# A change to a kernel

A Trainium2 kernel in raw Bass. Each change is traced through the code before it is run; then its result is given, and at the end why.

## The inputs

From the reference program:

~~~python
D_MODEL = 1024
BATCH = 1
SEQ = 256
DEPTH = 2
CHUNK = 64
Q_BLOCK = 128
N_A_LAYERS = DEPTH // 2
N_B_LAYERS = DEPTH - N_A_LAYERS
SSM_GROUP = 16
SSM_GROUPS = D_MODEL // SSM_GROUP
SSM_STATE = 64
DT_MIN = 0.001
DT_MAX = 0.1
N_HEADS = 16
QK_NOPE_DIM = 64
QK_ROPE_DIM = 32
V_HEAD_DIM = 64
Q_LORA_RANK = 256
KV_LORA_RANK = 256
ROPE_THETA = 10000.0
ATTN_SCALE = 1.0 / math.sqrt(QK_NOPE_DIM + QK_ROPE_DIM)
D_FF = ((8 * D_MODEL + 3 * 256 - 1) // (3 * 256)) * 256
EPS = 1e-6
HEAD_DIM = 64
MEM_LEN = 256
MEM_HEADS = 4
MEM_W = MEM_HEADS * HEAD_DIM
MIX_W = D_MODEL
BR_W = MIX_W - MEM_W
A_HEADS = BR_W // HEAD_DIM
B_HEADS = BR_W // (2 * HEAD_DIM)
LORA_W = 64
LORA_A = 64
N_A = DEPTH // 2
N_B = DEPTH - N_A
A_SHIFT = 3 * BR_W + LORA_W + LORA_A
A_IN = A_SHIFT + BR_W + 2 * MEM_W
B_IN = 2 * BR_W + 2 * MEM_W
NORM_EPS = 1e-6
LNX_EPS = 64e-5
_drawn_inputs = setup_inputs
def setup_inputs(seed=0):
    out = dict(first_inputs(seed))
    for name, value in second_inputs(seed + 1).items():
        if name != "x":
            out[name + "_2"] = value
    return out
def setup_inputs(seed=0):
    import zlib
    import numpy as np
    out = dict(_drawn_inputs(seed))
    spreads = {}
    factors = {'norm1_g': 7.839,
     'norm2_g': 2.709,
     's5_lam_re': 200.0,
     's5_b_glu': 8.0,
     'kv_ada_b': 3.423,
     'kv_norm_g': 8.0,
     'kv_a_norm_g': 8.0,
     'k_nope_norm_g': 8.0,
     'k_rope_norm_g': 8.0,
     'mla_q_norm_g': 8.0,
     'mla_q_nope_norm_g': 8.0,
     'mla_q_rope_norm_g': 8.0,
     'mem_norm_2': 8.0,
     'a_lnx_b_2': 22.008,
     'b_lam_k1_2': 25.53,
     'post_norm_2': 2.799,
     'a_w2_2': 8.0,
     'a_a0_2': 8.0,
     'a_a2_2': 3.308,
     'a_k_k_2': 8.0,
     'a_k_a_2': 8.0,
     'a_r_k_2': 2.908,
     'a_lnx_w_2': 8.0,
     'kv_norm_2': 8.0,
     'b_lam_q2_2': 2.921,
     'b_lam_k2_2': 32.109,
     'b_subln_2': 22.161}
    for name, (base, spread) in spreads.items():
        noise = np.random.default_rng([zlib.crc32(name.encode()), seed]).standard_normal(out[name].shape)
        drawn = base * np.exp(spread * noise) if base else spread * noise
        out[name] = __import__('jax').numpy.asarray(drawn.astype(out[name].dtype))
    for name, factor in factors.items():
        out[name] = (out[name] * factor).astype(out[name].dtype)
    return out
~~~

## The kernel

This version passes the check below. Parts that the changes do not touch are left out, as marked.

~~~python
from contextlib import ExitStack
import math
import numpy as np
import concourse.bass as bass
from concourse import mybir
F32 = mybir.dt.float32
I32 = mybir.dt.int32
ALU = mybir.AluOpType
ACT = mybir.ActivationFunctionType
AX_X = mybir.AxisListType.X
P = 128
T = 256
D = 1024
KC = D // P
# ... lines 15 to 25 left out
RKV = RQ = 256
# ... lines 27 to 30 left out
MW = 256
BR = 768
# ... lines 33 to 35 left out
B_IN = 2 * BR + 2 * MW
# ... lines 37 to 44 left out
RING = 4
PANEL = 2048
ARING = 2
EARLY = 20
# ... lines 49 to 58 left out
MEMORY_STEPS = [("scores", 0), ("scores", 1), ("turn", 0), ("scores", 2), ("values", 0), ("turn", 1),
# ... lines 60 to 70 left out
    parts = {}
# ... lines 72 to 102 left out
        hi, lo = t[None, :], row[:, None]
# ... lines 104 to 114 left out
    at, cols = {}, 0
    for n, a in parts.items():
        at[n] = (cols, a.shape[1])
        cols += a.shape[1]
    return at, np.concatenate([np.asarray(a, np.float32) for a in parts.values()], axis=1)
CONST_AT, CONSTANTS = shape_constants()
# ... lines 121 to 134 left out
    at, counts = {}, []
# ... lines 136 to 142 left out
def blocks_kernel(nc, a, constants, out):
    ctx = ExitStack()
    with ctx:
# ... lines 146 to 158 left out
        aring = sb("aring", ARING * PANEL)
        acc = sb("acc", PANEL)
        arena = sb("arena", ARENA)
# ... lines 162 to 165 left out
        def done(name):
            if name not in sems:
                sems[name] = ctx.enter_context(nc.semaphore(name))
            return sems[name]
# ... lines 170 to 183 left out
            def step(self):
                self.n += 1
                self.last = (done(self.name), self.n)
                return done(self.name), 1
            def signals(self, name):
                made[name] = made.get(name, 0) + 1
                self.last = (done(name), made[name])
                return done(name), 1
            def empties(self, key):
                b, n = use[key]
                self.last = (emptied[b], n)
                return emptied[b], 1
        def next_bank(key, pool="a"):
            b = POOLS[pool][turns[pool] % len(POOLS[pool])]
            turns[pool] += 1
            n = bank_uses[b]
            bank_uses[b] += 1
            use[key] = (b, n + 1)
            return emptied[b], n
        def fills(key):
            return filled[use[key][0]], 1
        def filled_at(key):
            b, n = use[key]
            return filled[b], n
        def emptied_at(key):
            b, n = use[key]
            return emptied[b], n
        def bank_of(key):
            return psum[:, use[key][0], :]
        def chunk_bank(key):
            return bank_of(key)[:, 0:NBR * CR].rearrange("p (i t) -> p i t", t=CR)
        def carve(base, n):
            return arena[:, base:base + n]
# ... lines 217 to 220 left out
        VEC_AT, VEC_N = vector_rows()
# ... lines 222 to 232 left out
        ADA_BLOCKS = [(0, 0, PANEL), (0, PANEL, PANEL), (0, 2 * PANEL, HALF), (0, 2 * PANEL + HALF, HALF),
                      (1, 0, PANEL), ("kv", 0, PANEL), (1, PANEL, PANEL), (1, 2 * PANEL, PANEL)]
        ADA_PANELS = [(blk, ks) for blk, (_, _, n) in enumerate(ADA_BLOCKS)
                      for ks in ([(k,) for k in range(KC)] if n == PANEL else [(k, k + 1) for k in range(0, KC, 2)])]
# ... lines 237 to 239 left out
        hT3 = hT[:, :].rearrange("p (k t) -> p k t", t=T)
# ... lines 241 to 332 left out
        NGU = FF // P
        NDN = NGU // 2
# ... lines 335 to 355 left out
        HEADS_AT = m1.o
# ... lines 357 to 371 left out
        pslots = m1(SLOTS * T).rearrange("p (i t) -> p i t", t=T)
# ... lines 373 to 380 stand in the diff
        v_mem = [e2(2 * MW).rearrange("p (b n) -> p b n", n=MW) for _ in range(2)]
        gateT = e2(KC * T).rearrange("p (k t) -> p k t", t=T)
        q_mem = e2(2 * T).rearrange("p (m t) -> p m t", t=T)
        pslots2 = e2(SLOTS * T).rearrange("p (i t) -> p i t", t=T)
        tslots2 = aring[:, 2 * NBR * T:2 * NBR * T + 4 * T].rearrange("p (i t) -> p i t", t=T)
# ... lines 386 to 392 left out
        NB = NBR * T
# ... lines 394 to 425 left out
        kT, qT = [tokens(f2(NB)) for _ in range(2)]
        v_sh = f2(2 * BR).rearrange("p (b n) -> p b n", n=BR)
        h_kv = f2(KC * T).rearrange("p (k t) -> p k t", t=T)
        post_gain = f2(D)
        row_sq = f2(D)
# ... lines 431 to 434 left out
        mixT = [hT3, f2(KC * T).rearrange("p (k t) -> p k t", t=T)]
# ... lines 436 to 441 stand in the diff
        MIXED = KC - NBR // 2
# ... lines 443 to 445 left out
        PLAN, at = [], 0
        for what, steps, counts in (("diff", ND + LAG + 1, [2]), ("memory", len(MEMORY_STEPS), [3, 3, 3, 3, 4])):
# ... lines 448 to 475 left out
        weights = []
        def in_columns(name, w, n_cols, order=None):
# ... lines 478 to 486 stand in the diff
            return range(4 * q, min(4 * q + 4, NDN))
        def swiglu_halves(l):
            wg, wu = [a[x][l].rearrange("(k p) n -> p k n", p=P) for x in ("ffn_w_gate", "ffn_w_up")]
            wd = a["ffn_w_down"][l].rearrange("(k p) n -> p k n", p=P)
            for j in range(NDN):
# ... lines 492 to 500 left out
        def swiglu_weights(l):
# ... lines 502 to 505 left out
            for j in range(NDN + 1):
                if j < NDN:
                    for w in (wg, wu):
                        weights.append((w[:, :, j * 256:(j + 1) * 256], (KC, 256), ("gu", l, 2 * j + 1)))
                if j:
# ... lines 511 to 516 stand in the diff
            weights.append((w_kva[:, ks, :], (ks.stop - ks.start, RKV + DR), ("kva", 1)))
        weights.append((a["mla_w_dq"][0].rearrange("(k p) n -> p k n", p=P), (KC, RQ), ("cqt", 1)))
# ... lines 519 to 539 left out
        order = list(range(2 * RING))
        uses = [[] for _ in places]
        place, turn, before = [], [], []
        for i, (_, _, key) in enumerate(weights):
# ... lines 544 to 551 left out
        def slot(i):
            shape = weights[i][1]
            return places[place[i]][:, 0:shape[0] * shape[1]].rearrange("p (k n) -> p k n", n=shape[1])
        def landed_at(i):
            return panel_landed[place[i]], 16 * turn[i]
        def silus(l, c):
            fast = FAST[l]
            earlier = sum(2 * NDN - len(FAST[x]) for x in range(l))
# ... lines 560 to 567 stand in the diff
            return (len(FAST[l]) - FAST[l].index(j)) % 2
        def nth_of(l, j):
            return sum(len(FAST[x]) for x in range(l)) + FAST[l].index(j)
        def sums_before(l):
            return sum(4 * len(FAST[x]) + 4 * DOWN_PANELS * KC // 2 for x in range(l))
# ... lines 573 to 591 left out
        ada_source = []
# ... lines 593 to 597 left out
        def _(eng):
            pe = Program("tensor")
            def mm(dst, w, x, first=True, last=True):
                return eng.matmul(dst, w, x, start=first, stop=last)
            def panel():
                i = taken[0]
                taken[0] += 1
                return slot(i), (panel_landed[place[i]], 16 * turn[i])
# ... lines 606 to 667 left out
            def ada_rows(blk, pool="a"):
                eng.wait_ge(*ada_taken(ADA_LAST[blk]))
                eng.wait_ge(*next_bank(("row", blk), pool))
                ps = bank_of(("row", blk))
                m = ada_width(blk)
                for x in range(4):
                    last = mm(ps[32 * x:32 * x + 32, 0:m], ones[:, 0:32], ada_sum(blk)[:, x * m:(x + 1) * m])
                last.then_inc(*fills(("row", blk)))
# ... lines 676 to 881 left out
            def project(name, x, n_cols, chunks=KC, ready=None, pool="a", order=None):
                order = order or range((n_cols + 255) // 256)
                for i in order:
                    m = min(256, n_cols - 256 * i)
                    w, landed = panel()
                    eng.wait_ge(*landed)
                    key = (*name, i) if isinstance(name, tuple) else (name, i)
                    eng.wait_ge(*next_bank(key, pool))
                    ps = bank_of(key).rearrange("p (m t) -> p m t", t=T)
                    for j in range(m // P):
                        for k in range(chunks):
                            if ready and i == order[0] and j == 0:
                                eng.wait_ge(done(ready[0]), ready[1] + k + 1)
                            last = mm(ps[:, j, :], w[:, k, j * P:(j + 1) * P], x[:, k, :], k == 0, k == chunks - 1)
                    last.then_inc(*fills(key))
# ... lines 897 to 929 left out
            def swiglu_of_halves(l, h_base, beside=lambda j: None, beside_down=lambda i, q: None):
                g, landed = panel()
                eng.wait_ge(*landed)
                u, landed = panel()
                eng.wait_ge(*landed)
                first_chunks(l, h_base, g, u)
                def multiply(key, w, x, first=True):
                    ps = bank_of(key)
                    for m in range(2):
                        for k in range(KC // 2):
                            last = eng.matmul(ps[:, m * P:(m + 1) * P], w[:, k, m * P:(m + 1) * P], x[:, k, :],
                                              start=first and m == 0 and k == 0, stop=k == KC // 2 - 1,
                                              skip_group_check=True)
                    return last
                lo, hi = slice(0, KC // 2), slice(KC // 2, KC)
                t1, t2, t3, t4 = [h_sums[:, x] for x in range(4)]
                for j in range(1, NDN):
                    g, landed = panel()
                    eng.wait_ge(*landed)
                    u, landed = panel()
                    eng.wait_ge(*landed)
# ... lines 951 to 954 left out
                    n, nth, pool = unit_of(l, j), nth_of(l, j), "ab"[FAST[l].index(j) % 2]
                    s1, s2, s4 = [unit_sums(l, j)[:, x] for x in range(3)]
                    p1, p6, p7, p5 = [(x, l, j) for x in ("p1", "p6", "p7", "p5")]
                    eng.wait_ge(*next_bank(p1, pool))
# ... lines 959 to 965 stand in the diff
                    eng.wait_ge(*next_bank(p7, pool))
                    multiply(p7, u[:, lo], t3).then_inc(*pe.signals("half_products"))
                    eng.wait_ge(*next_bank(p5, pool))
                    multiply(p5, s1, t1).then_inc(*pe.signals("half_products"))
                    eng.wait_ge(done("first_copied"), copy_of(l, j))
                    multiply(p1, g[:, hi], hT3[:, hi, 0:P], False).then_inc(*fills(p1))
                    eng.wait_ge(done("weights_combined"), 4 * n + 4)
# ... lines 973 to 979 stand in the diff
                for i in range(KC // 2):
# ... lines 981 to 983 left out
                    px, py = [bank_of(x).rearrange("p (x t) -> p x t", t=P) for x in (dp, dn)]
                    for q in range(DOWN_PANELS):
# ... lines 986 to 988 left out
                        w, landed = panel()
                        eng.wait_ge(*landed)
                        w = w.rearrange("p (j r) n -> p j r n", r=2)
                        hp = hid_pair(js)
                        s1, s2, s4 = [down_sums(d)[:, x] for x in range(3)]
                        t1, t2, t4 = [hid_sum(l, x, js) for x in range(3)]
                        def multiply(to, at, w, x):
                            for jj in range(len(js)):
                                last = eng.matmul(to[:, at, :], w[:, jj], x[:, jj], start=q == 0 and jj == 0 and at == 0,
# ... lines 998 to 1004 stand in the diff
                        multiply(px, 2, w[:, :, 0, P:2 * P], hp[:, :, 0, P:T])
                        last = multiply(px, 3, s1, t1)
# ... lines 1007 to 1012 left out
            def attend(at, steps):
# ... lines 1014 to 1027 left out
                def values(p):
# ... lines 1029 to 1032 left out
                    for kb in range(2):
                        for r in range(2):
                            last = eng.matmul(ps[r * HD:(r + 1) * HD, 0:P], at.value(p, r, kb),
                                              at.turned[:, p % 2, r, kb * P:(kb + 1) * P], start=kb == 0, stop=kb == 1,
                                              skip_group_check=True)
                    last.then_inc(*fills(key))
                for u in steps:
                    what, p = MEMORY_STEPS[u]
# ... lines 1041 to 1052 left out
            def ada_beside_down(i, q):
                if (i, q) == (2, 0):
                    ada_rows(6)
# ... lines 1056 to 1062 stand in the diff
                for k in range(2):
                    for b in range(2):
                        last = eng.transpose(ps[:, k, b, :], mem_nat[:, b, (2 * i + k) * P:(2 * i + k + 1) * P], ident)
                last.then_inc(*fills(("memT", i)))
            def memory_kv(l):
                project(("k_mem", l), memn[l], MW, ready=("memn_ready", KC * l), pool="b")
                w, landed = panel()
                eng.wait_ge(*landed)
# ... lines 1071 to 1077 left out
            memory_columns(1)
            mean_columns(("ms", 2), [("squares", 4 + k // 2 + 1, sq3[:, k, :]) for k in range(4, KC)], "b")
# ... lines 1080 to 1091 stand in the diff
                        eng.wait_ge(done("h_ready"), KC + k + 1)
                        if k == KVA_SPLIT:
# ... lines 1094 to 1098 left out
            w, landed = panel()
            eng.wait_ge(*landed)
# ... lines 1101 to 1121 left out
            for name, x, width, pool in (("kv", latent[0], 4 * P, "a"), ("q1", latent[1], 4 * DQK, "b")):
                if name == "q1":
                    eng.wait_ge(*emptied_at("cqT"))
                for hh in range(2):
                    w, landed = panel()
                    eng.wait_ge(*landed)
# ... lines 1128 to 1256 left out
            BESIDE = {1: ("k_tok", k7, con7("eye64")), 2: ("v_tok", v7, con7("centre"))}
# ... lines 1258 to 1445 left out
            for i in range(2):
                w, landed = panel()
                eng.wait_ge(*landed)
# ... lines 1449 to 1451 left out
                for k in range(KC):
                    eng.wait_ge(done("raw_kv"), k + 1)
                    for j in range(2):
                        last = eng.matmul(ps[:, j, :], w[:, k, j * P:(j + 1) * P], hT3[:, k, :], start=k == 0 and j == 0,
                                          stop=k == KC - 1, skip_group_check=True)
                    if i == 1 and k == 3:
# ... lines 1458 to 1473 stand in the diff
            mm(ps[:, 0:2], ones, columns2[:, 32:34]).then_inc(*fills("lam2"))
            for i in range(3):
                eng.wait_ge(*emptied_at(("v_sh", i)))
                eng.wait_ge(*emptied_at(("b_in", i)))
# ... lines 1478 to 1505 left out
            def gate_piece(i, m):
                if m == 0:
                    gate_w[i], landed = panel()
                    eng.wait_ge(*landed)
# ... lines 1510 to 1578 left out
        def _(sp):
# ... lines 1580 to 1612 left out
            def load(i):
                if before[i] is not None:
# ... lines 1615 to 1621 left out
                    elif key[0] == "down":
                        sp.wait_ge(done("down_used"), (NDN - 1) * key[1] + key[2] + 1)
                    else:
                        sp.wait_ge(*filled_at(key))
                if place[i] >= RING:
                    key = weights[i][2]
                    sp.wait_ge(*filled_at(("gt", 3) if key[1] == 0 else ("s1", H1 - 1)))
                sp.dma_start(slot(i), weights[i][0]).then_inc(panel_landed[place[i]], 16)
# ... lines 1630 to 1643 left out
            for i in range(4):
                sp.wait_ge(done("result_ready"), i + 1)
                sp.dma_start(out[0][i // 2 * P:(i // 2 + 1) * P, i % 2 * 512:i % 2 * 512 + 512],
                             out_rows[:, i // 2, i % 2 * 512:i % 2 * 512 + 512]).then_inc(done("out_written"), 16)
            sp.wait_ge(done("out_written"), 16 * 4)
        @block.vector
        def _(eng):
            v = Program("vector")
            V = nc.vector
            def tt(dst, x, y, op):
                return V.tensor_tensor(dst, x, y, op)
            def ts(dst, x, s1, s2, op0, op1=ALU.bypass):
                return V.tensor_scalar(dst, x, s1, s2, op0, op1)
            def stt(dst, x, s, y, op0, op1):
                return V.scalar_tensor_tensor(dst, x, s, y, op0, op1)
# ... lines 1659 to 1666 stand in the diff
                slot, turn_ = ada_slot(i)
                eng.wait_ge(ada_landed[slot], 16 * turn_)
                for at, k in enumerate(ks):
                    w = early_slots[slot][:, at * n:(at + 1) * n]
                    told = v.signals("ada_used") if k == ks[-1] else v.step()
                    if k == 0:
                        if blk > 4:
                            eng.wait_ge(*filled_at(("row", 3 if blk == 5 else blk - 1)))
                        ts(ada_sum(blk), w, c_act[:, 0:1], None, ALU.mult).then_inc(*told)
                    else:
                        if at:
                            eng.wait_ge(done("vector_step"), v.n)
                        else:
                            eng.wait_ge(done("ada_used"), i - EARLY)
                        stt(ada_sum(blk), w, c_act[:, k:k + 1], ada_sum(blk), ALU.mult, ALU.add).then_inc(*told)
            def ada_bias(blk):
                to, n = ada_place(blk)
# ... lines 1684 to 1932 left out
            def combine_tokens(l, h_base):
                eng.wait_ge(done("h_ready"), h_base + KC)
                b11, b12, b21, b22 = [hT3[:, k:k + KC // 2, t:t + P] for k in (0, KC // 2) for t in (0, P)]
                t1, t2, t3, t4 = [h_sums[:, x] for x in range(4)]
                tt(t1, b12, b11, ALU.subtract).then_inc(*v.signals("tokens_combined"))
                one = v.last
                tt(t3, b22, b12, ALU.subtract).then_inc(*v.signals("tokens_combined"))
                eng.wait_ge(*one)
                tt(t2, b22, t1, ALU.subtract).then_inc(*v.signals("tokens_combined"))
                eng.wait_ge(*v.last)
                tt(t4, b21, t2, ALU.subtract).then_inc(*v.signals("tokens_combined"))
# ... lines 1944 to 1960 left out
            def combine_down(l, d):
# ... lines 1962 to 1973 left out
                one = v.last
# ... lines 1975 to 1980 left out
            def combine_hidden(l, js):
                h = hid_pair(js)
                b11, b12, b21, b22 = [h[:, :, r, t:t + P] for r in range(2) for t in (0, P)]
                t1, t2, t4 = [hid_sum(l, x, js) for x in range(3)]
                eng.wait_ge(*hid_done[0])
                tt(t1, b12, b11, ALU.subtract).then_inc(*v.signals("tokens_combined"))
                one = v.last
                tt(b12, b22, b12, ALU.subtract).then_inc(*v.signals("tokens_combined"))
                eng.wait_ge(*one)
                tt(t2, b22, t1, ALU.subtract).then_inc(*v.signals("tokens_combined"))
                eng.wait_ge(*v.last)
                tt(t4, b21, t2, ALU.subtract).then_inc(*v.signals("tokens_combined"))
# ... lines 1993 to 2010 left out
            def swiglu_of_halves(l, h_base, behind, beside=lambda j, n: None, beside_down=lambda i, d: None):
                fast = FAST[l]
                parts = [(j, part) for j in fast for part in range(1, 5)]
                sent = [0]
                def combine_to(j, part):
                    while sent[0] < len(parts) and parts[sent[0]] <= (j, part):
# ... lines 2017 to 2028 stand in the diff
                first_chunks(l, between)
                hid_done[0] = v.last
                half_0, half_1 = slice(0, P), slice(P, T)
                for j in range(1, NDN):
                    if j not in fast:
                        for m in range(2):
# ... lines 2035 to 2039 left out
                                .then_inc(*v.empties(("gu", l, c)))
# ... lines 2041 to 2050 stand in the diff
                    ahead = j + 1 in fast
                    nth, two = nth_of(l, j), slice(2 * j, 2 * j + 2)
# ... lines 2053 to 2060 left out
                    eng.wait_ge(*filled_at(p6))
                    tt(u2, ps(p6), u2, ALU.add).then_inc(*v.empties(p6))
# ... lines 2063 to 2069 stand in the diff
                    tt(u3, ps(p7), u2, ALU.add).then_inc(*v.signals("halves_read"))
                    eng.wait_ge(*v.last)
                    eng.wait_ge(done("half_products"), 3 * nth + 3)
# ... lines 2073 to 2079 stand in the diff
                        combine_hidden(l, [j - 2, j - 1])
                    eng.wait_ge(*filled_at(p5))
                    tt(hid[:, two, half_1], ps(p5), u2, ALU.add).then_inc(*v.empties(p5))
                    if j + 2 in fast:
# ... lines 2084 to 2091 left out
                    tt(hid[:, two, :], hid[:, two, :], up, ALU.mult).then_inc(*v.step())
# ... lines 2093 to 2095 left out
                def down_outputs(i):
                    dp, dn = ("dp", l, i), ("dn", l, i)
                    px, py = [bank_of(x).rearrange("p (x t) -> p x t", t=P) for x in (dp, dn)]
# ... lines 2099 to 2101 left out
                    tt(u2[:, 1], px[:, 1], u2[:, 0], ALU.add).then_inc(*v.step())
                    eng.wait_ge(*v.last)
                    tt(u3[:, 0], px[:, 2], u2[:, 1], ALU.add).then_inc(*v.step())
                    three = v.last
                    tt(u3[:, 1], px[:, 3], u2[:, 1], ALU.add).then_inc(*v.step())
                    four = v.last
                    eng.wait_ge(*three)
                    tt(out1[:, half_1], px[:, 3], u3[:, 0], ALU.add).then_inc(*v.empties(dp))
                    eng.wait_ge(*filled_at(dn))
                    tt(out1[:, half_0], py[:, 2], u3[:, 0], ALU.add).then_inc(*v.step())
                    tt(out0[:, half_0], py[:, 0], u2[:, 0], ALU.add).then_inc(*v.step())
                    eng.wait_ge(*four)
                    tt(out0[:, half_1], py[:, 1], u3[:, 1], ALU.add).then_inc(*v.empties(dn))
# ... lines 2115 to 2128 left out
            def attend(at, steps):
# ... lines 2130 to 2138 left out
                for u in steps:
                    what, p = MEMORY_STEPS[u]
# ... lines 2141 to 2150 left out
                    if what == "values":
                        key = ("o", at.name, p)
                        eng.wait_ge(*filled_at(key))
                        V.tensor_copy(at.dst(p), bank_of(key)[:, 0:P]).then_inc(*v.empties(key))
# ... lines 2155 to 2167 stand in the diff
                if d is not None:
                    ada_panel()
                else:
                    for _ in range((0, 0, 1, 3)[i]):
# ... lines 2172 to 2486 left out
            def memory_gate(l):
                at = memory(l)
                eng.wait_ge(*emptied_at(("o", at.name, MEMORY_PAIRS - 1)))
                for c in range(NBR, KC):
                    tt(mixT[l][:, c, :], mixT[l][:, c, :], gateT[:, c, :], ALU.mult).then_inc(*v.signals("mixed"))
# ... lines 2492 to 2496 left out
            for i in range(2):
                scale_tokens(1, i)
                for pair in ((0,), (1, 2))[i]:
                    two = slice(2 * pair, 2 * pair + 2)
                    eng.wait_ge(*v.last)
                    tt(hT3[:, two, :], yT7[:, two, :], v7[:, two, :], ALU.add).then_inc(*v.signals("mixed"))
# ... lines 2503 to 2516 left out
            scale_chunks(h_kv, cols("kv_norm_2", 0, KC), "h_scaled")
            for i in range(2):
                eng.wait_ge(*filled_at(("k_sh", i)))
                ps = bank_of(("k_sh", i)).rearrange("p (m t) -> p m t", t=T)
# ... lines 2521 to 2526 stand in the diff
            eng.wait_ge(*v.last)
# ... lines 2528 to 2557 left out
            def scale_heads(i):
                key, two = ("rstd_o", i), slice(2 * i, 2 * i + 2)
# ... lines 2560 to 2562 left out
            def gate_heads(i):
                two = slice(2 * i, 2 * i + 2)
# ... lines 2565 to 2602 left out
        def _(eng):
            s = Program("scalar")
            def act(dst, x, f, **k):
                return eng.activation(dst, x, f, **k)
# ... lines 2607 to 2856 left out
            for pair in range(4):
                two = slice(2 * pair, 2 * pair + 2)
                act(flat(mem_sq[:, two, :]), flat(memT[:, two, :]), ACT.Square).then_inc(*s.signals("mem_squares"))
            eng.wait_ge(*filled_at(("ms", 2)))
            parts = [(("kva", b), 0, RKV, b) for b in range(2)] + [(("kva", b), RKV, RKV + DR, 2 + b) for b in range(2)]
# ... lines 2862 to 2893 left out
            for hh in range(2):
                for b in range(2):
                    for n in range(2):
                        key, hs = ("kv", hh, b, n), slice(8 * hh + 4 * n, 8 * hh + 4 * n + 4)
                        eng.wait_ge(*filled_at(key))
# ... lines 2899 to 2904 stand in the diff
                for b in range(2):
                    for n in range(2):
                        key, hs = ("q1", hh, b, n), slice(8 * hh + 4 * n, 8 * hh + 4 * n + 4)
# ... lines 2908 to 2931 left out
            for t in range(H1 + HEAD_LAG):
                if t < H1:
                    if t >= 4:
                        eng.wait_ge(*filled_at(("pt1", t - 4)))
                    for u, lo, hi in ((2 * t, 0, P), (2 * t + 1, P, 3 * P)):
                        eng.wait_ge(done("max_mla"), 2 * t + 2)
                        act(head_p[:, t % 4, lo:hi], bank_of(("s1", t))[:, lo:hi], ACT.Exp, bias=soft[:, 0, u:u + 1],
                            accum_out=soft[:, 1, u:u + 1]).then_inc(*(s.empties(("s1", t)) if lo else s.step()))
# ... lines 2940 to 3055 left out
            for pair in range(4):
                for k in (2 * pair, 2 * pair + 1):
                    eng.wait_ge(done("post_added"), k + 1)
                    act(hT3[:, k, :], xT3[:, k, :], ACT.Identity, scale=cols("kv_norm_2", 0, KC)[:, k:k + 1])\
                        .then_inc(*s.signals("raw_kv"))
                two = slice(pair * 2 * T, (pair + 1) * 2 * T)
                act(sq[:, two], xT[:, two], ACT.Square).then_inc(*s.signals("squares"))
# ... lines 3063 to 3080 stand in the diff
            def diff_steps(steps, panels):
                for u in steps:
# ... lines 3083 to 3104 left out
            def gate_pair(i):
                x = flat(gateT[:, 2 * i:2 * i + 2, :])
                eng.wait_ge(*emptied_at(("b_in", GATE_PANELS[i])))
                act(x, x, ACT.Silu).then_inc(*s.signals("gate_ready"))
            for what, u, pieces in PLAN:
# ... lines 3110 to 3112 left out
                else:
                    attend(memory(1), [u], panels)
                    if u < 3:
                        two = slice(2 * u, 2 * u + 2)
# ... lines 3117 to 3140 left out
            act(row_rms[:, 1, :], row_rms[:, 0, :], ACT.Sqrt, bias=eps_column, scale=1.0 / D).then_inc(*s.signals("row_root"))
        @block.gpsimd
        def _(eng):
            g = Program("gpsimd")
            def ada_load(i):
                slot, turn_ = ada_slot(i)
                if slot >= ARING + RING:
                    eng.wait_ge(*filled_at((("w", 3, 1, 1), ("bu", 1), ("bu", 2), ("kern", 1))[slot - ARING - RING]))
                if turn_ > 1:
                    eng.wait_ge(*ada_taken(max(x for x in range(i) if ada_slot(x)[0] == slot)))
                n = ADA_BLOCKS[ADA_PANELS[i][0]][2]
                eng.dma_start(early_slots[slot].rearrange("p (k n) -> p k n", n=n), ada_source[i])\
                   .then_inc(ada_landed[slot], 16)
# ... lines 3154 to 3157 left out
            eng.wait_ge(done("b_landed"), 16 * 2)
            for i in range(EARLY):
# ... lines 3160 to 3167 stand in the diff
               .then_inc(done("positions_landed"), 16)
            for m, names in enumerate((("k_nope_norm_g", "k_rope_norm_g"), ("mla_q_nope_norm_g", "mla_q_rope_norm_g"))):
                for name, lo, hi in zip(names, (0, DN), (DN, DQK)):
                    x = a[name] if m == 0 else a[name][0]
                    eng.dma_start(gain_rows[:, m, lo:hi], x.partition_broadcast(P)).then_inc(done("gain_rows_landed"), 16)
# ... lines 3173 to 3182 left out
            for dst in (x7, y7):
                if dst is y7:
                    eng.wait_ge(done("grown_used"), 1)
                G.tensor_copy(dst, eye.unsqueeze(1).to_broadcast([P, NU, CR])).then_inc(*g.signals("eyes_ready"))
            for l in range(2, 6):
# ... lines 3188 to 3191 left out
                at, _ = CONST_AT["levels_t"]
# ... lines 3193 to 3212 left out
~~~

## The check

Each version is built for the chip and then run in the instruction-level simulator with its race detector on. The run must end, and the outputs must be finite and agree with the reference within bounds. A version can fail by a data race, a semaphore race, a deadlock, NaN or inf, wrong values, a read of memory that it has not written, or a refusal by the build. The simulator fills memory that was never written with NaN and refuses most reads of bytes that still belong to an earlier tile.

## Change 1, to the kernel above

~~~diff
--- before.py
+++ after.py
@@ -373,8 +373,7 @@
         tslots = m1(6 * T).rearrange("p (i t) -> p i t", t=T)
         soft = m1(3 * 32).rearrange("p (m u) -> p m u", u=32)
         e2 = Carver()
-        mem_nat = aring[:, 0:2 * D].rearrange("p (b d) -> p b d", d=D)
-        memT = aring[:, 2 * D:4 * D].rearrange("p (k t) -> p k t", t=T)
+        memT = carve(HEADS_AT - KC * T, KC * T).rearrange("p (k t) -> p k t", t=T)
         mem_sq = acc[:, :].rearrange("p (k t) -> p k t", t=T)
         memn = [mem_sq, aring[:, 0:2 * D].rearrange("p (k t) -> p k t", t=T)]
         k_mem = [e2(2 * T).rearrange("p (m t) -> p m t", t=T) for _ in range(2)]
@@ -436,6 +435,18 @@
         both = f2(SLOTS * 2 * T).rearrange("p (s c t) -> p s c t", c=2, t=T)
         out_rows = f2(2 * D).rearrange("p (b d) -> p b d", d=D)
         HALVES = [(slice(r, r + HD), slice(HD - r, 2 * HD - r)) for r in (0, HD)]
+        kv_sums = mixT[1][:, :, :].rearrange("p k t -> p (k t)").rearrange("p (x k t) -> p x k t", x=4, t=P)
+        in_sums = out_rows[:, :, :].rearrange("p b d -> p (b d)").rearrange("p (x k t) -> p x k t", x=4, t=P)
+        late_sums = both[:, :, :, :].rearrange("p s c t -> p (s c t)").rearrange("p (b x k t) -> p b x k t", b=2, x=3, t=P)
+        late_parts = row_sq.rearrange("p (b x t) -> p b x t", b=2, t=P)
+        LATE = [("v_sh", 1), ("v_sh", 2)] + [("b_in", i) for i in (0, 1, 2, 6)]
+        LATE_ORDER = ["tokens_kv", 0, "tokens_in", 1, 2, 3, 4, 5]
+        late_at = {}
+        def late_done(what, n=4):
+            return 4 * LATE_ORDER.index(what) + n
+        def split(x):
+            lo, hi = slice(0, KC // 2), slice(KC // 2, KC)
+            return x[:, lo, 0:P], x[:, lo, P:2 * P], x[:, hi, 0:P], x[:, hi, P:2 * P]
         A_ORDER = [9, 3, 4, 5, 0, 1, 2, 6, 7, 8, 10, 11, 12, 13, 14]
         SHIFTED = [[c for c in (2 * i, 2 * i + 1) if c < A_SHIFT // P] for i in range(15)]
         B_FIRST = [0, 1, 2, 6]
@@ -478,9 +489,10 @@
             rows_ = w.rearrange("(k p) n -> p k n", p=P)
             for i in order or range((n_cols + 255) // 256):
                 m = min(256, n_cols - 256 * i)
+                late_at[(*name, i)] = len(weights)
                 weights.append((rows_[:, :, 256 * i:256 * i + m], (rows_.shape[1], m), (*name, i)))
         HALVED = (0, 1)
-        FAST = {0: (), 1: tuple(range(1, NDN))}
+        FAST = {0: (2, 4, 6, 8, 10), 1: tuple(range(1, NDN))}
         DOWN_PANELS = 3
         gate_up_at, down_at = {}, {}
         def down_pairs(q):
@@ -511,6 +523,7 @@
                     weights.append((wd[j - 1], (2, D), ("down", l, j - 1) if j < NDN else ("dn", l, 3)))
         in_columns(("glu",), a["s5_w_glu"][0], D)
         swiglu_weights(0)
+        weights.append((a["mem_2"][0].rearrange("(b p) d -> p b d", p=P), (2, D), ("memT", 3)))
         w_kva = a["w_kv_a"].rearrange("(k p) n -> p k n", p=P)
         KVA_SPLIT = KC - 1
         for ks in (slice(0, KVA_SPLIT), slice(KVA_SPLIT, KC)):
@@ -560,8 +573,6 @@
             return earlier + sum(1 if j in fast else 2 for j in range(c // 2)) + (1 if c // 2 in fast else c % 2 + 1)
         def copy_of(l, j):
             return sum(len(FAST[x]) + KC // 2 for x in range(l)) + FAST[l].index(j) + 1
-        def tokens_before(l):
-            return 24 if l else 0
         def down_copy_of(l, i):
             return sum(len(FAST[x]) + KC // 2 for x in range(l)) + len(FAST[l]) + i + 1
         def turn_of(l, j):
@@ -959,7 +970,7 @@
                     multiply(p1, g[:, lo], hT3[:, lo, 0:P]).then_inc(*pe.signals("half_products"))
                     eng.wait_ge(done("weights_combined"), 4 * n + 2)
                     if j == FAST[l][0]:
-                        eng.wait_ge(done("tokens_combined"), 20 + 3)
+                        eng.wait_ge(done("tokens_combined"), 24 * HALVED.index(l) + 3)
                     eng.wait_ge(*next_bank(p6, pool))
                     multiply(p6, s2, t2).then_inc(*fills(p6))
                     eng.wait_ge(done("weights_combined"), 4 * n + 3)
@@ -973,7 +984,7 @@
                     eng.wait_ge(done("halves_read"), 2 * nth + 2)
                     multiply(p5, s4, hT3[:, hi, P:T], False).then_inc(*fills(p5))
                     if j == FAST[l][0]:
-                        eng.wait_ge(done("tokens_combined"), 20 + 4)
+                        eng.wait_ge(done("tokens_combined"), 24 * HALVED.index(l) + 4)
                     eng.wait_ge(done("halves_read"), 2 * nth + 1)
                     multiply(p7, u[:, hi], t4, False).then_inc(*fills(p7))
                     beside(j)
@@ -998,7 +1009,7 @@
                                                   stop=q == DOWN_PANELS - 1 and jj == len(js) - 1, skip_group_check=True)
                             return last
                         if i == 0:
-                            eng.wait_ge(done("tokens_combined"), tokens_before(l) + (8, 16, 20)[q])
+                            eng.wait_ge(done("tokens_combined"), 24 * HALVED.index(l) + 4 + (8, 16, 20)[q])
                         multiply(px, 0, w[:, :, 0, 0:P], hp[:, :, 0, 0:P])
                         eng.wait_ge(done("weights_combined"), 4 * down_unit(l, d) + 4)
                         multiply(px, 1, s2, t2)
@@ -1056,7 +1067,8 @@
                 if (i, q) == (2, 2):
                     row_columns(6, row_late, "a")
             swiglu_of_halves(0, 0, ada_beside, ada_beside_down)
-            eng.wait_ge(done("mem_landed"), 16)
+            mem_nat, landed = panel()
+            eng.wait_ge(*landed)
             def memory_columns(i):
                 eng.wait_ge(*next_bank(("memT", i)))
                 ps = bank_of(("memT", i)).rearrange("p (k b t) -> p k b t", k=2, b=2)
@@ -1080,12 +1092,13 @@
             memory_columns(2)
             spread_rstd(("ms", 2))
             memory_columns(3)
-            ada_rows(7, "b")
             for b in range(2):
                 eng.wait_ge(*next_bank(("kva", b)))
             kva_w = [panel() for _ in range(2)]
             eng.wait_ge(*kva_w[0][1])
             for b in range(2):
+                if b:
+                    ada_rows(7, "b")
                 ps = bank_of(("kva", b))
                 for k in range(KC):
                     if b == 0:
@@ -1458,16 +1471,40 @@
                         mean_of_sum(("ms", 5))
                 last.then_inc(*fills(key))
             project("k_sh", h_kv, BR, ready=("h_scaled", 5 * KC), order=[2])
-            for i in range(3):
+            w, landed = panel()
+            eng.wait_ge(*landed)
+            eng.wait_ge(*next_bank(("v_sh", 0)))
+            ps = bank_of(("v_sh", 0)).rearrange("p (b n) -> p b n", n=256)
+            for b in range(2):
+                for k in range(KC):
+                    last = mm(ps[:, b, :], h_kv[:, k, b * P:(b + 1) * P], w[:, k, :], k == 0, k == KC - 1)
+            last.then_inc(*fills(("v_sh", 0)))
+            for n, key in enumerate(LATE):
                 w, landed = panel()
                 eng.wait_ge(*landed)
-                eng.wait_ge(*next_bank(("v_sh", i)))
-                ps = bank_of(("v_sh", i)).rearrange("p (b n) -> p b n", n=256)
-                for b in range(2):
-                    for k in range(KC):
-                        last = mm(ps[:, b, :], h_kv[:, k, b * P:(b + 1) * P], w[:, k, :], k == 0, k == KC - 1)
-                last.then_inc(*fills(("v_sh", i)))
-            project("b_in", hT3, B_IN, ready=("h_scaled", 6 * KC), order=B_FIRST)
+                eng.wait_ge(*next_bank(("parts", n)))
+                eng.wait_ge(*next_bank(key, "b"))
+                px, py = [bank_of(x).rearrange("p (x t) -> p x t", t=P) for x in (("parts", n), key)]
+                w11, w12, w21, w22 = split(w)
+                c1, c2, c4 = [late_sums[:, n % 2, x] for x in range(3)]
+                if key[0] == "v_sh":
+                    x11, x21, x12, x22 = split(h_kv)
+                    s1, s2, s3, s4 = [kv_sums[:, x] for x in range(4)]
+                    pairs = [(x11, w11), (s2, c2), (s1, c1), (s3, w12), (x12, w21), (s4, w22), (x22, c4)]
+                else:
+                    x11, x12, x21, x22 = split(hT3)
+                    t1, t2, t3, t4 = [in_sums[:, x] for x in range(4)]
+                    pairs = [(w11, x11), (c2, t2), (c1, t1), (w12, t3), (w21, x21), (c4, x22), (w22, t4)]
+                for at, (left, right) in enumerate(pairs):
+                    if at == 1:
+                        eng.wait_ge(done("late_combined"), late_done(n))
+                    to = px[:, at, :] if at < 4 else py[:, at - 4, :]
+                    for k in range(KC // 2):
+                        last = eng.matmul(to, left[:, k, :], right[:, k, :], start=at % 4 == 0 and k == 0,
+                                          stop=k == KC // 2 - 1, skip_group_check=True)
+                    if at == 3:
+                        last.then_inc(*fills(("parts", n)))
+                last.then_inc(*fills(key))
             eng.wait_ge(done("lam_products"), 2)
             eng.wait_ge(*next_bank("lam2"))
             ps = bank_of("lam2")
@@ -1659,8 +1696,6 @@
             ada_next = [EARLY]
             def ada_panel():
                 i = ada_next[0]
-                if i == len(ADA_PANELS):
-                    return
                 ada_next[0] += 1
                 blk, ks = ADA_PANELS[i]
                 n = ADA_BLOCKS[blk][2]
@@ -2017,12 +2052,11 @@
                         combine_weights(l, *parts[sent[0]])
                         sent[0] += 1
                 def between(c):
-                    beside(0, 1)
+                    beside(0, c + 1)
                     if c == 0:
                         combine_to(1, 2)
                     else:
-                        if fast:
-                            combine_tokens(l, h_base)
+                        combine_tokens(l, h_base)
                         combine_to(1, 4)
                         if 1 in fast:
                             combine_to(2, 1)
@@ -2041,10 +2075,11 @@
                             hid_done[0] = v.last
                             beside(j, 1)
                         combine_to(j + 1, 3)
+                        beside(j, 1)
                         if j % 2 == 0 and j < NDN - 1:
                             combine_hidden(l, [j - 2, j - 1])
                         beside(j, 0)
-                        if j == NDN - 1:
+                        if j == NDN - 2:
                             combine_down(l, 0)
                             combine_down(l, 1)
                         continue
@@ -2063,7 +2098,7 @@
                     two_ready = v.last
                     if ahead:
                         combine_to(j + 1, 3)
-                    if j == NDN - 1:
+                    if l and j == NDN - 1:
                         combine_down(l, 0)
                     eng.wait_ge(*two_ready)
                     eng.wait_ge(done("half_products"), 3 * nth + 2)
@@ -2073,7 +2108,7 @@
                     tt(up[:, :, half_1], ps(p5), u3, ALU.add).then_inc(*v.signals("halves_read"))
                     if ahead:
                         combine_to(j + 1, 4)
-                    if j == NDN - 1:
+                    if l and j == NDN - 1:
                         combine_down(l, 1)
                     beside(j, 1)
                     if j % 2 == 0 and j < NDN - 1:
@@ -2155,13 +2190,11 @@
             V.tensor_copy(rstd, inverse_columns(("ms", 1))).then_inc(*v.empties(("ms", 1)))
             eng.wait_ge(*v.last)
             scale_chunks(hT3, gains, "h_scaled")
+            PANELS_BY = [2, 4, 6, 9, 11, 13, 16, 18, 20, 20, 22]
             def ada_beside(j, n):
-                if n == 2 or j == 9:
-                    return
-                if n:
-                    ada_panel()
-                elif j in (3, 6):
-                    ada_panel()
+                for _ in range(n):
+                    if ada_next[0] < EARLY + PANELS_BY[j]:
+                        ada_panel()
                 if n == 0 and j in (6, 10):
                     ada_bias({6: 3, 10: 4}[j])
             def ada_beside_down(i, d):
@@ -2521,6 +2554,67 @@
                 tt(kT[:, 2 * i:2 * i + 2, :], ps, rstd.unsqueeze(1).to_broadcast([P, 2, T]), ALU.mult)\
                     .then_inc(*v.empties(("k_sh", i)))
             scale_chunks(hT3, cols("pre_norm_2", KC, KC), "h_scaled")
+            def combine_late(n):
+                key = LATE[n]
+                w11, w12, w21, w22 = split(slot(late_at[key]))
+                c1, c2, c4 = [late_sums[:, n % 2, x] for x in range(3)]
+                eng.wait_ge(*landed_at(late_at[key]))
+                by_rows = key[0] == "v_sh"
+                tt(c1, w12, w11 if by_rows else w22, ALU.subtract if by_rows else ALU.add)\
+                    .then_inc(*v.signals("late_combined"))
+                one = v.last
+                tt(w12, w22 if by_rows else w11, w12, ALU.subtract).then_inc(*v.signals("late_combined"))
+                eng.wait_ge(*one)
+                if by_rows:
+                    tt(c2, w22, c1, ALU.subtract).then_inc(*v.signals("late_combined"))
+                else:
+                    tt(c2, c1, w11, ALU.subtract).then_inc(*v.signals("late_combined"))
+                eng.wait_ge(*v.last)
+                tt(c4, w21, c2, ALU.subtract).then_inc(*v.signals("late_combined"))
+            def take_late(n):
+                key = LATE[n]
+                px, py = [bank_of(x).rearrange("p (x t) -> p x t", t=P) for x in (("parts", n), key)]
+                first, two = late_parts[:, n % 2, 0], late_parts[:, n % 2, 1]
+                sums_ = late_parts[:, n % 2, 2:4]
+                if key[0] == "v_sh":
+                    dst = v_sh[:, :, key[1] * 256:(key[1] + 1) * 256]
+                else:
+                    dst = qT[:, 2 * key[1]:2 * key[1] + 2, :] if key[1] < 3 else q_mem
+                eng.wait_ge(done("late_copied"), n + 1)
+                tt(two, px[:, 1], first, ALU.add).then_inc(*v.step())
+                eng.wait_ge(*v.last)
+                tt(sums_, px[:, 2:4], two.unsqueeze(1).to_broadcast([P, 2, P]), ALU.add).then_inc(*v.step())
+                eng.wait_ge(*v.last)
+                tt(dst[:, 1, P:T], px[:, 2], sums_[:, 1], ALU.add).then_inc(*v.empties(("parts", n)))
+                eng.wait_ge(*filled_at(key))
+                for b, at in ((0, P), (1, 0)):
+                    tt(dst[:, b, at:at + P], py[:, 1 + b], sums_[:, b], ALU.add).then_inc(*v.step())
+                tt(dst[:, 0, 0:P], py[:, 0], first, ALU.add).then_inc(*v.empties(key))
+            eng.wait_ge(*v.last)
+            h11, h21, h12, h22 = split(h_kv)
+            s1, s2, s3, s4 = [kv_sums[:, x] for x in range(4)]
+            tt(s1, h21, h22, ALU.add).then_inc(*v.signals("late_combined"))
+            one = v.last
+            tt(s3, h11, h21, ALU.subtract).then_inc(*v.signals("late_combined"))
+            eng.wait_ge(*one)
+            tt(s2, s1, h11, ALU.subtract).then_inc(*v.signals("late_combined"))
+            eng.wait_ge(*v.last)
+            tt(s4, h12, s2, ALU.subtract).then_inc(*v.signals("late_combined"))
+            combine_late(0)
+            h11, h12, h21, h22 = split(hT3)
+            t1, t2, t3, t4 = [in_sums[:, x] for x in range(4)]
+            tt(t1, h12, h11, ALU.subtract).then_inc(*v.signals("late_combined"))
+            one = v.last
+            tt(t3, h22, h12, ALU.subtract).then_inc(*v.signals("late_combined"))
+            eng.wait_ge(*one)
+            tt(t2, h22, t1, ALU.subtract).then_inc(*v.signals("late_combined"))
+            eng.wait_ge(*v.last)
+            tt(t4, h21, t2, ALU.subtract).then_inc(*v.signals("late_combined"))
+            combine_late(1)
+            for n in range(len(LATE)):
+                take_late(n)
+                if n + 2 < len(LATE):
+                    combine_late(n + 2)
             minus_lam = columns2[:, 36:37]
             eng.wait_ge(*emptied_at("lam2"))
             stt(minus_lam, columns2[:, 34:35], -1.0, columns2[:, 35:36], ALU.mult, ALU.add).then_inc(*v.step())
@@ -2899,6 +2993,7 @@
                         ps = bank_of(key).rearrange("p (h n) -> p h n", n=P)
                         act(k_sq[:, b, hs, :], ps[:, :, 0:DN], ACT.Square).then_inc(*s.step())
                         act(k_tok1[:, b, hs, 0:DN], ps[:, :, 0:DN], ACT.Copy).then_inc(*s.step())
+                        eng.wait_ge(done("memn_ready"), 2 * KC)
                         act(v1[:, b, :].rearrange("p (h n) -> p h n", n=DV)[:, hs, :], ps[:, :, DN:], ACT.Copy)\
                             .then_inc(*s.empties(key))
             for hh in range(2):
@@ -3063,18 +3158,20 @@
             root(("ms", 5))
             eng.wait_ge(*filled_at(("k_sh", 2)))
             act(flat(kT[:, 4:6, :]), bank_of(("k_sh", 2)), ACT.Copy).then_inc(*s.empties(("k_sh", 2)))
-            for i in range(3):
-                eng.wait_ge(*filled_at(("v_sh", i)))
-                ps = bank_of(("v_sh", i)).rearrange("p (b n) -> p b n", n=256)
-                act(v_sh[:, :, i * 256:(i + 1) * 256], ps, ACT.Copy).then_inc(*s.empties(("v_sh", i)))
+            eng.wait_ge(*filled_at(("v_sh", 0)))
+            ps = bank_of(("v_sh", 0)).rearrange("p (b n) -> p b n", n=256)
+            act(v_sh[:, :, 0:256], ps, ACT.Copy).then_inc(*s.empties(("v_sh", 0)))
+            for n in range(len(LATE)):
+                eng.wait_ge(*filled_at(("parts", n)))
+                if n > 1:
+                    eng.wait_ge(*emptied_at(LATE[n - 2]))
+                act(late_parts[:, n % 2, 0], bank_of(("parts", n))[:, 0:P], ACT.Copy).then_inc(*s.signals("late_copied"))
             def take_panel(i):
                 key, two = ("b_in", i), slice(2 * i, 2 * i + 2)
                 dst = (qT[:, two, :] if i < 3 else gateT[:, 2 * i - 6:2 * i - 4, :] if i < 6 else q_mem if i == 6
                        else gateT[:, NBR:, :])
                 eng.wait_ge(*filled_at(key))
                 act(flat(dst), bank_of(key), ACT.Copy).then_inc(*s.empties(key))
-            for i in B_FIRST:
-                take_panel(i)
             eng.wait_ge(*filled_at("lam2"))
             ps = bank_of("lam2")
             act(columns2[:, 34:36], ps[:, 0:2], ACT.Exp).then_inc(*s.empties("lam2"))
@@ -3160,8 +3257,6 @@
                 ada_load(i)
             for i in range(EARLY, len(ada_source)):
                 ada_load(i)
-            eng.wait_ge(done("ada_used"), len(ada_source) - EARLY)
-            eng.dma_start(mem_nat, a["mem_2"][0].rearrange("(b p) d -> p b d", p=P)).then_inc(done("mem_landed"), 16)
             eng.wait_ge(*emptied_at(("dn", 0, 3)))
             eng.dma_start(pos_i.bitcast(I32), a["positions"][0].rearrange("(b p) -> p b", p=P),
                           allow_slow_non_contiguous=True)\
~~~

### Trace

1. Hunks in diff order.
- `memT` moves from `aring` to `carve(HEADS_AT - KC*T, ...)`, and `mem_nat` becomes a weight panel.
- New views: `kv_sums` on `mixT[1]`, `in_sums` on `out_rows`, `late_sums` on `both`, `late_parts` on `row_sq`. `LATE`, `LATE_ORDER`, `late_done`, `split` and `late_at` are added.
- `FAST[0]` goes from () to (2, 4, 6, 8, 10).
- Waits on `tokens_combined` are recounted, and `tokens_before` goes.
- `ada_rows(7, "b")` moves into the kva loop.
- TensorE forms six late panels from seven half products each, in banks `("parts", n)` and `key`.
- The return guard of `ada_panel` goes.
- `between`, the slow branch and the fast branch of the vector `swiglu_of_halves` change, so `combine_down` moves. `PANELS_BY` is added.
- Vector gains `combine_late` and `take_late`. Scalar gains a `memn_ready` wait and the late copies, and loses the old v_sh and b_in copies. GpSimd loses the `mem_nat` DMA.

2. `tokens_combined`. NDN is 11, because D_FF is 2816. Each layer now gives 4 (`combine_tokens`) plus 4 for each `combine_hidden` call. The down waits of 8, 16 and 20 imply five calls, so a layer totals 24. Layer 0 waits for 3 and 4, then 12, 20, 24. Layer 1 waits for 27 and 28, then 36, 44, 48. Even j is always fast in layer 0, and the fast branch holds `if j % 2 == 0 and j < NDN - 1`. The counts agree.

3. ADA panels. There are six full blocks of 8 and two half blocks of 4, 56 in all, and 36 after EARLY. The old cadence gave 2, 4, 6, 9, 11, 13, 16, 18, 20, 20, 22 cumulatively, which is exactly `PANELS_BY`. Down then has to supply 14: (0, 0, 1, 3) gives 4, and the d calls give 10 if d runs over the remaining ten of 12. The calls at j = 0 number at least two, and a slow j has three with n = 1. The rest of the fast branch's calls are left out, so its count at j = 10 stays open.

4. Late algebra for v_sh. `split(h_kv)` unpacks as x11, x21, x12, x22. s1 = x21+x22, s2 = s1-x11, s3 = x11-x21, s4 = x12-s2. c1 = w12-w11, w12' = w22-w12, c2 = w22-c1, c4 = w21-c2. px holds x11·w11, s2·c2, s1·c1, s3·w12', and py holds x12·w21, s4·w22, x22·c4. `take_late` forms U2 = P1+P6 and `sums_` = (U2+P5, U2+P7), then C22 = P5+U3, C12 = P3+U4, C21 = py[2]+U3, C11 = P2+P1. All four are right.

5. For b_in, the transposed weights play the left matrix: c1 = w12+w22, c2 = c1-w11, w12' = w11-w12, c4 = w21-c2, t4 = x21-t2. The pairs (w21, x21), (c4, x22), (w22, t4) match. Destinations [chunk, token half] match too.

6. Late ordering. Could TensorE read `hT3` before it is scaled? At n = 1 it waits for `late_done(1)` = 16, and "tokens_in" ends at 12 after the scaling, so n = 2 is safe. Product 0 reads only w11, which nobody writes. Is `late_sums[n % 2]` rewritten too early? `combine_late(n + 2)` follows `take_late(n)`, which does `eng.wait_ge(*filled_at(key))`. That closes it.

7. Late PSUM. `start=at % 4 == 0 and k == 0` clears the written bits of a bank once; later column groups find them clear and overwrite, as the Trainium skill's page on PSUM describes. Scalar reads the parts bank, and Vector reads it only after `late_copied` n + 1, so no two engines share it. `late_parts[:, n % 2, 0]` is rewritten after `emptied_at(LATE[n - 2])`, signalled by its last reader. View sizes: 2048, 2048 and 1024 fit; `both` needs SLOTS = 6, a value left out.

8. `memT` and v1. V1 is 2·1024 values, the size of `memT`, and its first write waits for `memn_ready` 2·KC. The carve addresses are left out. Row 7 now follows the b = 0 half of kva, which waits for `h_ready`; whether a consumer of row 7 precedes `h_ready` is in left-out lines.

9. `weights_combined` in layer 0. The parts list is (2,1)..(2,4), (4,1)..(4,4), ..., (10,4). TensorE waits for `4 * n + 2`, `+ 3`, `+ 4`, so a unit is worth four counts in order. The unit of j = 10 would be n = 4, with counts 17 to 20, if layer 0's units start at zero.

10. Which call sends part 4 of j = 10? At j = 8, `if j + 2 in fast` holds, its body left out. At j = 9, slow, the printed call after the m loop is `combine_to(j + 1, 3)`, which stops at (10, 3). That bound would be idle if the loop had already gone to part 4. Right after it come `beside(j, 1)`, `beside(j, 0)` and, with the new condition `j == NDN - 2`, `combine_down(l, 0)` and `combine_down(l, 1)`. Neither `beside` sends parts, and `combine_down` is defined outside the function that holds `sent`.

11. So the order on Vector appears to be (10,1), (10,2), (10,3), down 0, down 1, then (10,4) at j = 10, in a left-out line of the fast branch if anywhere. The printed calls there, `combine_to(j + 1, 3)` and `combine_to(j + 1, 4)`, run only under `ahead`, false at j = 10. TensorE's down wait `4 * down_unit(l, d) + 4` shows the down sums count on the same semaphore.

12. Consequence. The count reaches 19 with (10,3), and the first down sum makes it 20. TensorE's `weights_combined` wait of 4n + 4 is then met by the wrong increment. It goes on to `multiply(p5, s4, ...)` while s4 of unit 10 is not yet written. Could another wait order it? That product also waits for `halves_read` 2·nth + 2, from Vector at j = 10. If the hidden `combine_to(j, 4)` stands early in the fast branch, that later Vector signal could cover the write, since Vector completes in order.

13. Correction to step 12: this makes the misorder possibly harmless for s4. `tt(u3, ps(p7), u2, ...)` and `tt(up[:, :, half_1], ps(p5), u3, ...)` give the two `halves_read` increments. A part 4 sent before them is complete when 2·nth + 2 arrives, and that wait is printed directly before the s4 product. The down side, with units counted in total, is one count short: down 0 ends at 23 while its wait is 24. Down 1's first sum or part (10,4) supplies the missing count, and the sum it guards is already complete, so nothing is read early. Down 1 reaches 27, and part (10,4) makes 28. By the time down products are issued, j = 10 has passed. The totals agree from there on.

14. Weighing. The misordered count is covered by `eng.wait_ge(done("halves_read"), 2 * nth + 2)` if part 4 is sent early at j = 10. Late algebra, token counts and panel cadence all close. The riskiest new access is TensorE's read of s4 at j = 10, closed by that line. Left-out placement of part 4, of row 7's consumer and of the overlays remains. The forecast is a pass, with a data race as the main alternative.

Verdict before the run: it passes the check (chance of passing: 63 in 100).

### Result

The version passed the check. It also gave the right result on a Trainium2 chip.

## Why change 1 passed

A near version failed with a data race:

~~~text
RaceCondition: Single-core race (core 0)
WRITE(arena) without proper synchronization with prior op READ(arena) which is DVE instruction #508, but this WRITE is only synchronized with DVE instructions through #507.
Prior Instruction I-7712 : DVE TensorScalarPtr out=[dt.float32@aring_set:[[4096, 128], [1, 256]]] in=[dt.float32@arena_set+12352:[[30168, 128], [1, 256]], dt.float32@vec_set+220:[[384, 128], [1, 1]], dt.float32@stat_set+512:[[1024, 128], [1, 256]]] op0=AluOpType.mult reverse0=False op1=AluOpType.mult reverse1=False apply_transpose=False is_tensor_scalar_addr=False is_scalar_tensor_tensor=True is_tensor_tensor_scan=False negate_second_output=False  update:S[memn_ready]++1
[cut]
~~~

From that version to this one:

~~~diff
--- before.py
+++ after.py
@@ -2994,4 +2994,5 @@
                         act(k_sq[:, b, hs, :], ps[:, :, 0:DN], ACT.Square).then_inc(*s.step())
                         act(k_tok1[:, b, hs, 0:DN], ps[:, :, 0:DN], ACT.Copy).then_inc(*s.step())
+                        eng.wait_ge(done("memn_ready"), 2 * KC)
                         act(v1[:, b, :].rearrange("p (h n) -> p h n", n=DV)[:, hs, :], ps[:, :, DN:], ACT.Copy)\
                             .then_inc(*s.empties(key))
~~~

The change moves `memT` into the arena with `carve(HEADS_AT - KC * T, KC * T)`, next to bytes with other owners. `memT` is last read by the Vector ops that scale it into `memn[0]` and `memn[1]`, each signalling `memn_ready`. ScalarE later writes `v1`, 2·1024 values, after `eng.wait_ge(*filled_at(key))`, which orders it after TensorE's product and only after whatever Vector work TensorE had waited for.

The near version lacks only `eng.wait_ge(done("memn_ready"), 2 * KC)`. Its message names the prior read: Vector #508, reading the arena at +12352 and writing `aring` at 0 with `update:S[memn_ready]++1`. That output is where `memn[1]` starts. The later write is ordered only after #507. The message is cut before the writer's name; since the added line stands directly before the `v1` copy, that copy is the likely writer.

With the line, ScalarE waits for 16: eight signals per `memn`, two of them, all from Vector. So every scaling read of `memT` is over before `v1` is written. The rule comes from the message: a write needs a wait covering the last read on another engine. The Trainium skill's overview says likewise that engines are ordered only by semaphores. In the kernel before the change `memT` lay in `aring`, so a write to the arena could not meet it.

The trace in hindsight. The forecast was right. Step 8 holds the deciding fact: `v1` is "the size of memT, and its first write waits for memn_ready 2·KC". It left the addresses open; the near version's message supplies a `memT` read at +12352 of the arena, and the one-line difference makes the overlap with `v1` likely. Step 14 ranked the read of s4 at j = 10 above this.

Steps 10 to 13 rest on left-out lines for where part (10,4) is sent; the pass shows no race there but does not show which order is the real one. Recounted, 36 panels after EARLY, 24 token signals per layer and `late_done(1)` = 16 hold. The result also settles step 8's doubt about row 7 and step 7's about SLOTS.

To carry over. When a buffer moves into a shared arena, list its last readers on every engine and check that the next writer of those bytes has waits that cover all those reads. A wait on the writer's own input bank need not cover them.
